# A change to a kernel

A Trainium2 kernel in raw Bass. Each change is traced through the code before it is run; then its result is given, and at the end why.

## The inputs

From the reference program:

~~~python
D_MODEL = 1024
BATCH = 1
SEQ = 256
DEPTH = 2
HEAD_DIM = 64
BLOCK = 128
A_Q_HEADS = 8
A_KV_HEADS = 2
A_WINDOW = 128
B_Q_HEADS = 8
B_KV_HEADS = 2
CMP_LEN = 32
CMP_STRIDE = 16
CMP_HIDDEN = 128
SLC_LEN = 64
N_SLC = 16
N_LOCAL_SLC = 2
B_WINDOW = 512
D_FF = 2816
CONV_WIDTH = 3
ROPE_THETA = 10000.0
EPS = 1e-6
TINY = 1e-30
A_WIDTH = A_Q_HEADS * HEAD_DIM
A_KV_WIDTH = A_KV_HEADS * HEAD_DIM
B_WIDTH = B_Q_HEADS * HEAD_DIM
B_KV_WIDTH = B_KV_HEADS * HEAD_DIM
N_NSA_GATES = 3 * B_Q_HEADS
IN_SIZES = (A_WIDTH, A_KV_WIDTH, A_KV_WIDTH,
            B_WIDTH, B_KV_WIDTH, B_KV_WIDTH, B_KV_WIDTH, B_KV_WIDTH, B_KV_WIDTH, B_KV_WIDTH,
            N_NSA_GATES, D_MODEL, D_MODEL)
IN_COLS = sum(IN_SIZES)
MIX_WIDTH = D_MODEL
ATTN_HEADS = 8
ATTN_HEAD_DIM = 64
ATTN_DIM = ATTN_HEADS * ATTN_HEAD_DIM
CONV_DIM = D_MODEL // 4
POOL_WINDOWS = (2, 4, 8, 16)
N_POOL_GROUPS = len(POOL_WINDOWS)
POOL_DIM = D_MODEL // 4
POOL_GD = POOL_DIM // N_POOL_GROUPS
Q_BLOCK = 128
def setup_inputs(seed=0):
    out = dict(first_inputs(seed))
    for name, value in second_inputs(seed + 1).items():
        if name != "x":
            out[name + "_2"] = value
    return out
def setup_inputs(seed=0):
    import zlib
    import numpy as np
    out = dict(_drawn_inputs(seed))
    spreads = {}
    factors = {'cmp_b1': 4.194, 'ffn_conv_b': 3.927, 'pool_scale_2': 4.378}
    for name, (base, spread) in spreads.items():
        noise = np.random.default_rng([zlib.crc32(name.encode()), seed]).standard_normal(out[name].shape)
        drawn = base * np.exp(spread * noise) if base else spread * noise
        out[name] = __import__('jax').numpy.asarray(drawn.astype(out[name].dtype))
    for name, factor in factors.items():
        out[name] = (out[name] * factor).astype(out[name].dtype)
    return out
~~~

## The kernel

This version passes the check below. Parts that the changes do not touch are left out, as marked.

~~~python
from contextlib import ExitStack
import numpy as np
import concourse.bass as bass
from concourse import mybir
F32 = mybir.dt.float32
F32R = mybir.dt.float32r
I32 = mybir.dt.int32
ALU = mybir.AluOpType
ACT = mybir.ActivationFunctionType
AX_X = mybir.AxisListType.X
ds = bass.ds
P = 128
S = 256
D = 1024
KD = D // P
DEPTH = 2
FF = 2816
KF = FF // P
HD = 64
# ... lines 20 to 22 left out
SCALE = HD ** -0.5
# ... lines 24 to 28 left out
HALF = 512
TWO_PI = 2.0 * np.pi
PI_A = 6.28125
PI_B = float(np.float32(np.round((TWO_PI - PI_A) * 2.0 ** 20) / 2.0 ** 20))
# ... lines 33 to 38 stand in the diff
for _k, _w in CONST.items():
    CONST_AT[_k] = (_n, _w)
    _n += _w
CONST_COLS = _n
def host_constants():
    c = np.zeros((P, CONST_COLS), np.float32)
    def put(name, a):
        at, w = CONST_AT[name]
        c[:, at:at + w] = np.asarray(a, np.float32).reshape(P, w)
    i = np.arange(P)
    put("ident", np.eye(P))
# ... lines 50 to 69 left out
RINGP = 5
class Plan:
# ... lines 72 to 82 left out
    def token_major(self, groups, skew):
        n, c0, base = len(groups), self.chunks, self.passes
        def done(i, th):
            return base + i + 1 + (skew if th and i >= n - skew else 0)
        for i, (_, ks) in enumerate(groups):
            self.size.append(len(ks) * HALF)
            self.free.append(("pass", done(i, 1)))
        self.chunks += n
        self.passes += n + skew
        return dict(c=c0, groups=groups, skew=skew, late=n - skew < n // 2, half=(done(n // 2 - 1, 0), done(n // 2 - 1, 1)),
                    last=(done(n - 1, 0), done(n - 1, 1)))
# ... lines 94 to 97 left out
        return self.token_major([(dh, list(range(x, y))) for dh in range(2) for x, y in zip(cuts, cuts[1:])], 3)
    def out(self):
        return self.token_major([(dh, list(range(x, x + 4))) for dh in range(2) for x in (0, 4)], 3)
    def first_block(self):
# ... lines 102 to 108 left out
        p["mix_tile"] = [t for kind, _, _, t in p["branch"] if kind == "mix"]
# ... lines 110 to 112 left out
    def second_block(self):
        p = {"up": [self.up()], "down": [self.down()]}
        p["in"] = [self.wide(2) for _ in range(10)]
        p["out"] = self.out()
        p["up"].append(self.up())
# ... lines 118 to 123 stand in the diff
VALS = [5, 13, 15]
KEYS = [(4, KA), (12, KS), (14, KW)]
UNITS = [(g, qb, hs) for g in range(2) for qb, hs in
         ((0, [4 * g + r for r in range(4)]), (1, [4 * g, 4 * g + 1]), (1, [4 * g + 2, 4 * g + 3]))]
MAPS = [(u, 0) for u in range(6)] + [(u, b) for u in range(6) for b in (1, 2)]
LAST_MAP = list(range(6)) + [7 + 2 * u for u in range(6)]
def build(nc, a, out):
    ctx = ExitStack()
    top = [(nc.sbuf_base + 31) // 32 * 32]
    def sb(name, shape, dt=F32, at=None):
        size = (int(np.prod(shape[1:])) * 4 + 31) // 32 * 32
        if at is None:
            at = top[0]
            top[0] += size
        return nc.alloc_sbuf_tensor_at(name, list(shape), dt, offset=at), at, at + size
# ... lines 139 to 141 left out
    hsA = sb("hsA", [P, KD, 2 * S], F32R)[0]
    hsB, hsB_at, hsB_end = sb("hsB", [P, KD, 2 * S], F32R)
# ... lines 144 to 147 left out
    low, low_at, _ = sb("low", [P, 4, S])
    ns = sb("ns", [P, 2, 8])[0]
    cq, cq_at, _ = sb("cq", [P, 2, S])
# ... lines 151 to 154 left out
    nones = sb("nones", [P, P])[0]
    col = sb("col", [P, 2])[0]
    vecT = sb("vecT", [P, 20])[0]
# ... lines 158 to 170 left out
    VC = sb("VC", [16, 2, HD], at=cq_at)[0]
    H = sb("H", [P, 2, D], at=hsB_at)[0]
    GS = sb("GS", [48, 2 * S], at=hsB_at)[0]
    RH = sb("RH", [P, 2, 16, 60], F32R, at=hsB_at + 8192)[0]
    wg = sb("wg", [P, DEPTH, KD, 24], at=hsB_at + 8192)[0]
    HC = sb("HC", [P, 2, 30], at=hsB_at + 8192 + 7680)[0]
# ... lines 177 to 183 stand in the diff
        assert w[0] <= ws_end, (name, w[0], ws_end)
        return h
    U1 = ws("U1", [P, 16, S])
    QR = ws("QR", [P, 4, S])
    KSW = ws("KSW", [P, 3, S])
    rows_at = w[0]
    PB = ws("PB", [P, RINGP, 512])
    PC = sb("PC", [P, 2, 8, 16], at=w[0])[0]
    PT = ws("PT", [P, 2, 512])
    SGE = ws("SGE", [P, 6, S])
    w[0] = ws_at
    SG = ws("SG", [P, 4, S])
    TA = ws("TA", [P, 4, S])
    MX = ws("MX", [P, 2, S])
    MS = ws("MS", [P, KD, 2 * S], F32R)
# ... lines 199 to 207 stand in the diff
    ones = sb("ones", [1, P], at=ws_at + 4 * D)[0]
    w[0] = rows_at
    rows = ws("rows", [P, 6, P])
    posi = ws("posi", [P, S], I32)
    ang = ws("ang", [P, 6, S])
    assert top[0] <= nc.sbuf_usable_end, (top[0], nc.sbuf_usable_end)
    PCT = U1[0:16, 8:16, :].rearrange("p (n j) t -> p n (j t)", n=4)
    bank = [ctx.enter_context(nc.psum_tensor(f"bank{n}", [P, 512], F32)) for n in range(8)]
    def C(name):
        at, n = CONST_AT[name]
        return const[:, at:at + n]
    ident = C("ident")
    B1, PSC, CV2 = 0, 4, 8
    def sem(name):
        return ctx.enter_context(nc.semaphore(name))
    landed = [sem(f"landed{n}") for n in range(RAW)]
    whi_ready, wlo_ready = sem("whi_ready"), sem("wlo_ready")
    rows_in, params_in, wg_in, consts_in, ident_in, masks_in = sem("rows_in"), sem("params_in"), sem("wg_in"), sem("consts_in"), sem("ident_in"), sem("masks_in")
    x_in, g1_in, g2_in = [sem("x_in0"), sem("x_in1")], sem("g1_in"), sem("g2_in")
    cleared, angles_ready, tables_ready, params_ready = sem("cleared"), sem("angles_ready"), sem("tables_ready"), sem("params_ready")
    rows_t, rows_out, out_done = sem("rows_t"), sem("rows_out"), sem("out_done")
    act_seq, dve_seq, pool_seq = sem("act_seq"), sem("dve_seq"), sem("pool_seq")
    sum_ready, low_ready, tile_out, pass_done = sem("sum_ready"), sem("low_ready"), sem("tile_out"), sem("pass_done")
    ss_ready, bias_ready, r_ready = sem("ss_ready"), sem("bias_ready"), sem("r_ready")
    yg_ready, x_ready, h_ready, ht_ready = sem("yg_ready"), sem("x_ready"), sem("h_ready"), sem("ht_ready")
    hi_ready, hs_ready = sem("hi_ready"), sem("hs_ready")
    wg_hi, wg_split, gates_part, gates_copied = sem("wg_hi"), sem("wg_split"), sem("gates_part"), sem("gates_copied")
    cur_ready, gain_ready = sem("cur_ready"), sem("gain_ready")
    gates_sum, gates_ready = sem("gates_sum"), sem("gates_ready")
    swap_ready, swap_used = sem("swap_ready"), sem("swap_used")
    cosmul_ready, rope_done, kswap_done = sem("cosmul_ready"), sem("rope_done"), sem("kswap_done")
    vt_ready, vt_out = sem("vt_ready"), sem("vt_out")
    cmp_in, cmp_hi, cmp_rhs, cmp_hid = sem("cmp_in"), sem("cmp_hi"), sem("cmp_rhs"), sem("cmp_hid")
    cmp_kv, cmp_kv_out = sem("cmp_kv"), sem("cmp_kv_out")
    cmp_z, cmp_x, cmp_e, cmp_p = sem("cmp_z"), sem("cmp_x"), sem("cmp_e"), sem("cmp_p")
    cmp_t, cmp_t_out = sem("cmp_t"), sem("cmp_t_out")
    scores_ready, nmax_ready, exp_ready, inv_ready = sem("scores_ready"), sem("nmax_ready"), sem("exp_ready"), sem("inv_ready")
    probs_ready, pt_ready, pt_out, pv_done = sem("probs_ready"), sem("pt_ready"), sem("pt_out"), sem("pv_done")
# ... lines 246 to 252 stand in the diff
    sc_ready, pool_in, pool_sum = sem("sc_ready"), sem("pool_in"), sem("pool_sum")
    block = ctx.enter_context(nc.Block())
    def parts(c):
# ... lines 256 to 299 left out
        return bank[EXTRA[t] if t in EXTRA else PLACED.get(t, t % 4)]
# ... lines 301 to 311 left out
    def z_bank(h):
        return bank[(4, 5, 2, 3)[h % 4]]
    class Seq:
        def __init__(self, eng, s):
            self.eng, self.s, self.n = eng, s, 0
        def link(self, ins):
            self.n += 1
            ins.then_inc(self.s, 1)
            self.eng.wait_ge(self.s, self.n)
    @block.sync
    def _(sp):
# ... lines 323 to 341 left out
        def panel(c, w_, c0):
            v = w_[:, c0:c0 + 256].rearrange("(k p) n -> p k n", p=P)
            d = raw[:, c % RAW, :].rearrange("p (k n) -> p k n", n=256)
            load(c, [(d[:, x:x + 4], v[:, x:x + 4]) for x in (0, 4)])
# ... lines 346 to 350 left out
        def token_major(stage, w_):
            for i, (dh, ks) in enumerate(stage["groups"]):
                c, n = stage["c"] + i, len(ks)
                v = w_[ks[0] * P:(ks[0] + n) * P, half(dh)].rearrange("(k p) n -> p k n", p=P)
                d = raw[:, c % RAW, 0:n * HALF].rearrange("p (k n) -> p k n", n=HALF)
                load(c, [(d[:, x:y], v[:, x:y]) for x, y in ((0, n // 2), (n // 2, n))])
        at = CONST_AT["mask_cmp"][0]
# ... lines 358 to 360 left out
        for L, p in enumerate(PLAN.one):
# ... lines 362 to 387 left out
            for j, (c, _) in enumerate(p["up"]):
# ... lines 389 to 391 left out
            token_major(p["down"], a["ffn_w_down"][L])
        for L, p in enumerate(PLAN.two):
            n = 2 * DEPTH + 3 * L
            def ffn(f, n_):
                for j, (c, _) in enumerate(p["up"][f]):
                    two(c, [a[nm][L, f, :, j * P:j * P + P] for nm in ("ffn_w_gate_2", "ffn_w_up_2")])
                    if j == 6:
                        gains(n_)
# ... lines 400 to 406 stand in the diff
            ffn(1, n + 3)
        for th in range(2):
            sp.wait_ge(x_ready, x_at(LAST, th, 1))
# ... lines 410 to 412 left out
    def _(act):
        seq = Seq(act, act_seq)
        cut, squares = [0], [0]
        def f(out_, in_, func, **kw):
            if func == ACT.Copy:
                return nc.scalar.activation(out_, in_, func, **kw)
            kw.setdefault("bias", 0.0)
            kw.setdefault("scale", 1.0)
            return nc.scalar.activation(out_, in_, func, **kw)
        def split_to(c, part=1):
            while cut[0] < min(2 * c + part + 1, 2 * PLAN.chunks):
# ... lines 424 to 429 left out
                f(whi[c_ % RING][:, x:y], raw[:, c_ % RAW, x:y], ACT.Copy).then_inc(whi_ready, 1)
        def low_copy(t, n=S, scale=1.0):
            act.wait_ge(sum_ready, t + 1)
            if t in EXTRA:
                act.wait_ge(tile_out, t - 3)
            f(low[:, t % 4, 0:n], tile_bank(t)[:, n:2 * n], ACT.Copy, scale=scale).then_inc(low_ready, 1)
# ... lines 436 to 446 left out
        def rsqrt(n, th, which, factor):
# ... lines 448 to 451 left out
            f(ns[:, th, k + 3:k + 4], ns[:, th, k + 3:k + 4], ACT.Exp, scale=-0.5).then_inc(r_ready, 1)
# ... lines 453 to 471 left out
        def high(n, th):
            for dh in range(2):
                act.wait_ge(ht_ready, h_at(n, th, dh))
                hT = y_bank(th, dh)[:, :].rearrange("p (k t) -> p k t", t=P)
                f(hsA[:, 4 * dh:4 * dh + 4, th * P:th * P + P], hT, ACT.Copy).then_inc(hi_ready, 1)
        def token_major(n, tiles):
            stage = STAGES[n - 1]
            steps = len(stage["groups"])
            for i in range(steps - stage["skew"] + 1):
                split_to(stage["c"] + i + 3)
                if i == min(steps // 2, steps - stage["skew"]):
                    act.preload_act_table_set("natural_log_exp_and_others")
                    act.wait_ge(tile_out, tiles)
                    first_square(n, 0)
                    if not stage["late"]:
                        first_square(n, 1)
            return stage["c"] + steps - stage["skew"] + 4
# ... lines 489 to 505 left out
        for L, p in enumerate(PLAN.one):
            n0, t0 = 2 * L, p["in"][0][1]
            in_cs = [c for c, _ in p["in"]] + [p[k][n][0] for n in range(2) for k in ("early", "cmp")]
            for c in range(12):
# ... lines 510 to 548 left out
                if c in (9, 11):
                    n = c // 2 - 4
                    act.wait_ge(tile_out, p["cmp"][n][1] + 1)
                    f(HC[:, n, :], HC[:, n, :], ACT.Gelu_apprx_tanh,
                      bias=vecT[:, B1 + 2 * L + n:B1 + 2 * L + n + 1]).then_inc(cmp_hid, 1)
# ... lines 554 to 563 left out
            done = len(MAPS) * L
            for i in range(len(MAPS) + SKEW + 3):
# ... lines 566 to 583 left out
                if 0 <= m < len(MAPS):
                    act.wait_ge(pt_ready, done + m + 1)
                    if m >= 2:
                        act.wait_ge(pv_done, done + m - 1)
                    f(PT[:, m % 2, :], bank[6 + m % 2][:, :], ACT.Copy).then_inc(pt_out, 1)
                if i < len(MAPS):
# ... lines 590 to 592 left out
                    s_ = st[:, i % RINGP]
                    act.wait_ge(nmax_ready, done + i + 1)
# ... lines 595 to 602 left out
            def sigmoids(j):
                g_ = gate_place(j)
                for n in range(2):
                    f(g_[:, n, :], g_[:, n, :], ACT.Sigmoid).then_inc(sg_ready, 1)
            for j in range(EARLY):
                if 0 < j < 3:
                    low_copy(p["fill"] + 1 + j)
                if j == 0:
                    act.wait_ge(tile_out, fourth + 2)
                sigmoids(j)
            def mixed_hi(x):
                for m in range(2):
                    j = 2 * x + m
                    act.wait_ge(mix_ready, 8 * L + j + 1)
                    f(MS[:, j, 0:S], MX[:, m, :], ACT.Copy).then_inc(mix_hi, 1)
            for n_, (kind, x, c, t) in enumerate(p["branch"]):
# ... lines 619 to 624 left out
                if kind == "gate":
                    act.wait_ge(tile_out, t + 2)
# ... lines 627 to 633 left out
            for j, (c, t) in enumerate(p["up"]):
# ... lines 635 to 642 left out
                for n in range(2):
                    act.wait_ge(tile_out, t + n + 1)
# ... lines 645 to 647 left out
                    f(CB[:, s, n, :], UB[:, s, n, 2:S + 2], ACT.Identity,
                      scale=convT[:, 2, k:k + 1], bias=convT[:, 3, k:k + 1]).then_inc(c0_ready, 1)
# ... lines 650 to 653 left out
        for L, p in enumerate(PLAN.two):
            n0 = 2 * DEPTH + 3 * L
            def ffn(k, n_):
                hid0 = KF * (DEPTH + 2 * L + k)
                act.preload_act_table_set("silu_and_others")
                for j, (c, t) in enumerate(p["up"][k]):
# ... lines 660 to 662 left out
                    act.wait_ge(tile_out, t + 1)
                    if j >= 2:
                        act.wait_ge(hid_ready, hid0 + j - 1)
                    f(CB[:, j % 2, 0, :], UB[:, j % 2, 0, 2:S + 2], ACT.Silu).then_inc(act_ready, 1)
                    split_to(c + 3, 1)
# ... lines 668 to 673 stand in the diff
                    low_copy(t + k, scale=SCALE if n < 2 else 1.0)
                for q in range(4):
                    if (8 + q) // 2 + 1 == n:
                        act.wait_ge(vt_ready, 3 * DEPTH + 4 * L + q + 1)
# ... lines 678 to 710 stand in the diff
    @block.vector
    def _(dve):
        seq = Seq(dve, dve_seq)
        v = nc.vector
        cut = [0]
        def split_to(c, part=1):
            while cut[0] < min(2 * c + part + 1, 2 * PLAN.chunks):
# ... lines 718 to 721 left out
                v.tensor_tensor(wlo[c_ % RING][:, x:y], raw[:, c_ % RAW, x:y], whi[c_ % RING][:, x:y].bitcast(F32), ALU.subtract)\
                    .then_inc(wlo_ready, 1)
        def tile_sum(t, dst, n=S, scale=1.0):
            b = t % 4
            dve.wait_ge(low_ready, t + 1)
            if scale == 1.0:
                v.tensor_tensor(dst, tile_bank(t)[:, 0:n], low[:, b, 0:n], ALU.add).then_inc(tile_out, 1)
            else:
                v.scalar_tensor_tensor(dst, tile_bank(t)[:, 0:n], scale, low[:, b, 0:n], ALU.mult, ALU.add).then_inc(tile_out, 1)
        def bias(n, th, which, factor):
            dve.wait_ge(ss_ready, ss_at(n, th, 2 * which))
            k = 4 * which
            v.tensor_scalar(ns[:, th, k + 2:k + 3], ns[:, th, k:k + 1], factor / D, factor * EPS, ALU.mult, ALU.add).then_inc(bias_ready, 1)
        def gained(n, th, dh):
            v.tensor_tensor(H[:, th, half(dh)], y_bank(th, dh)[:, :], G1[:, half(dh)], ALU.mult).then_inc(yg_ready, 1)
# ... lines 737 to 743 left out
        def norm(n, next_c):
            for th in range(2):
# ... lines 746 to 749 left out
                for dh in range(2):
                    v.scalar_tensor_tensor(X[:, th, half(dh)], H[:, th, half(dh)], ns[:, th, 3:4], X[:, th, half(dh)],
                                           ALU.mult, ALU.add).then_inc(x_ready, 1)
# ... lines 753 to 764 left out
        def scaled(n, th):
# ... lines 766 to 770 left out
            for dh in range(2):
                v.scalar_tensor_tensor(H[:, th, half(dh)], X[:, th, half(dh)], ns[:, th, 7:8],
                                       G2[:, half(dh)] if n else bank[6 + dh][:, :], ALU.mult, ALU.mult).then_inc(h_ready, 1)
# ... lines 774 to 780 left out
        def token_major(n):
            stage = STAGES[n - 1]
            steps = len(stage["groups"])
            for i in range(steps - stage["skew"] + 1):
                split_to(stage["c"] + i + 3)
                if i == min(steps // 2, steps - stage["skew"]):
                    first_gains(n, (0,) if stage["late"] else (0, 1))
            return stage["c"] + steps - stage["skew"] + 4
# ... lines 789 to 833 left out
        for L, p in enumerate(PLAN.one):
            n0, t0 = 2 * L, p["in"][0][1]
# ... lines 836 to 844 left out
            def cmp_build(n):
# ... lines 846 to 848 left out
                for g in range(2):
                    src = U1[HD * g:HD * g + HD, KCB + n, :].rearrange("p (c l) -> p l c", l=16)
                    for par in range(2):
                        for h in range(2):
                            ins = v.tensor_tensor(
# ... lines 854 to 898 left out
            for qb in range(2):
                for par in range(2):
                    ins = v.tensor_tensor(PC[:, qb, par:8:2, 0:N_CMP], z[par][:, qb, :, 0:N_CMP],
# ... lines 902 to 917 left out
            done = len(MAPS) * L
            for i in range(len(MAPS) + SKEW + 3):
# ... lines 920 to 923 left out
                if i < len(MAPS):
# ... lines 925 to 928 left out
                    s_ = st[:, i % RINGP]
# ... lines 930 to 937 left out
                    if br == 0:
                        seq.link(ins)
                        ins = v.tensor_tensor(s_[:, 2, 0:nh], s_[:, 0, 0:nh], sink[:, L, hd], ALU.add)
                    ins.then_inc(nmax_ready, 1)
                m = i - 1
                if 0 <= m < len(MAPS):
# ... lines 944 to 946 left out
                    s_ = st[:, m % RINGP]
# ... lines 948 to 952 left out
                    v.reciprocal(s_[:, 3, 0:nh], s_[:, 1, 0:nh]).then_inc(inv_ready, 1)
# ... lines 954 to 956 left out
                if m in LAST_MAP:
# ... lines 958 to 960 left out
                    v.tensor_tensor(dst(1), src, dst(0).bitcast(F32), ALU.subtract).then_inc(o_done, 1)
            def mixed_lo(x):
                for m in range(2):
                    j = 2 * x + m
                    dve.wait_ge(mix_hi, 8 * L + j + 1)
                    v.tensor_tensor(MS[:, j, S:2 * S], MX[:, m, :], MS[:, j, 0:S].bitcast(F32), ALU.subtract).then_inc(mix_split, 1)
# ... lines 967 to 991 left out
            dve.wait_ge(ht_ready, h_at(n0 + 1, 1, 1))
            seq.link(v.memset(UB[:, :, :, 0:2], 0.0))
            def conv(j):
                y = CB[:, j % 2]
                for k in (1, 0):
                    for n in range(2):
# ... lines 998 to 1002 left out
                        ins = v.scalar_tensor_tensor(y[:, n, :], UB[:, j % 2, n, k:S + k], convT[:, k, at:at + 1], y[:, n, :],
# ... lines 1004 to 1020 left out
        for L, p in enumerate(PLAN.two):
            n0 = 2 * DEPTH + 3 * L
            def ffn(k, n_):
                hid0 = KF * (DEPTH + 2 * L + k)
                for j, (c, t) in enumerate(p["up"][k]):
                    if j >= 2:
                        dve.wait_ge(hid_ready, hid0 + j - 1)
                    for n in range(2):
                        tile_sum(t + n, UB[:, j % 2, n, 2:S + 2])
                    split_to(c + 3)
                nxt = token_major(n_)
                norm(n_, nxt)
            ffn(0, n0 + 1)
# ... lines 1034 to 1060 stand in the diff
    @block.gpsimd
    def _(pool):
        seq = Seq(pool, pool_seq)
        g_ = nc.gpsimd
        def product(hid0, j, other, t=None):
# ... lines 1066 to 1068 left out
            if t is not None:
                pool.wait_ge(tile_out, t + 2)
# ... lines 1071 to 1074 left out
            g_.tensor_tensor(dst[:, S:2 * S], HB[:, j % 2, :], dst[:, 0:S].bitcast(F32), ALU.subtract).then_inc(hid_ready, 1)
        def pin(dst, src, s_):
            pool.dma_start(dst, src).then_inc(s_, 16)
# ... lines 1078 to 1098 left out
        for L, p in enumerate(PLAN.one):
            t0 = p["in"][0][1]
            for r, t in enumerate(ROPE):
                pool.wait_ge(tile_out, t0 + t + 1)
                if r >= 2:
                    pool.wait_ge(rope_done, 11 * L + r - 1)
                g_.tensor_tensor(cq[:, r % 2, :], U1[:, PLACE[t], :], cosT[:, :], ALU.mult).then_inc(cosmul_ready, 1)
# ... lines 1106 to 1118 left out
            for j in range(KD):
# ... lines 1120 to 1122 left out
                pool.wait_ge(tile_out, p["mix_tile"][q] + mix_order(q).index((m, 1)) + 1)
                g_.tensor_tensor(TA[:, 2 * m, :], TA[:, 2 * m, :], sg[:, 0, :], ALU.mult)
                seq.link(g_.tensor_tensor(TA[:, 2 * m + 1, :], TA[:, 2 * m + 1, :], sg[:, 1, :], ALU.mult))
                if j >= 2:
                    pool.wait_ge(mix_split, 8 * L + j - 1)
                g_.tensor_tensor(MX[:, m, :], TA[:, 2 * m, :], TA[:, 2 * m + 1, :], ALU.add).then_inc(mix_ready, 1)
# ... lines 1129 to 1131 left out
        for L, p in enumerate(PLAN.two):
            def ffn(k):
                for j, (_, t) in enumerate(p["up"][k]):
                    product(KF * (DEPTH + 2 * L + k), j, UB[:, j % 2, 1, 2:S + 2], t)
# ... lines 1136 to 1157 stand in the diff
                for k in range(2 + 2 * n):
                    w_ = 1 << k
                    seq.link(g_.tensor_tensor(PS[:, k + 1, 16:], PS[:, k, 16:], PS[:, k, 16 - w_:16 + S - w_], ALU.add))
                d = PS[:, 0, 16:]
                cnt = C("count").rearrange("p (n c) -> p n c", n=2)
                for hf in range(2):
                    rr = slice(HD * hf, HD * hf + HD)
                    sm = PS[rr, 1 + 2 * n + hf, 16:]
                    seq.link(g_.tensor_scalar(d[rr, :], sm, C("width")[rr, n:n + 1], 1.0, ALU.mult, ALU.mult))
# ... lines 1167 to 1172 stand in the diff
        mm = nc.tensor.matmul
        g32 = dict(skip_group_check=True)
        def chunk_here(c):
            pe.wait_ge(wlo_ready, 2 * c + 2)
        def tile(t, c, ks, beside=None, n=S):
            out_, slot = tile_bank(t), c % RING
            assert t not in EXTRA
            if t >= 4:
                pe.wait_ge(tile_out, t - 3)
            for x, (at, rhs) in enumerate(ks):
                def high():
                    return mm(out_[:, 0:2 * n], whi[slot][:, at:at + P], rhs[:, 0:2 * n], start=x == 0, stop=False, **g32)
# ... lines 1185 to 1212 left out
        def enter(n, chunks, at):
            def both(k, th):
                return hsA[:, k, :].rearrange("p (x t) -> p x t", x=2)[:, :, th * P:th * P + P]
            for c, t in chunks:
                pe.wait_ge(whi_ready, 2 * c + 2)
                for dh in range(2):
                    pe.wait_ge(hs_ready, h_at(n, 0, dh))
                    for m in range(2):
                        if dh == 0 and t + m >= 4 and t + m not in EXTRA:
                            pe.wait_ge(tile_out, t + m - 3)
# ... lines 1223 to 1251 left out
        def token_major(n, src, waits=None, insert=None):
            stage = STAGES[n - 1]
            groups, skew, c0 = stage["groups"], stage["skew"], stage["c"]
            steps, k_end = len(groups), groups[-1][1][-1]
            def products(i, th, ks=None):
                dh, mine = groups[i]
                s = (c0 + i) % RING
                y = y_bank(th, dh)[:, :]
                for x, k in enumerate(mine):
                    if ks is not None and k not in ks:
                        continue
                    if waits is not None and th == 0 and dh == 0:
                        pe.wait_ge(*waits(k))
                    hi, lo = src[:, k, th * P:th * P + P], src[:, k, S + th * P:S + th * P + P]
                    mm(y, hi, whi[s][:, x * HALF:x * HALF + HALF], start=k == 0, stop=False, **g32)
                    mm(y, lo, whi[s][:, x * HALF:x * HALF + HALF], start=False, stop=False, **g32)
                    ins = mm(y, hi, wlo[s][:, x * HALF:x * HALF + HALF], start=False, stop=k == k_end, **g32)
                return ins
            for i in range(steps - skew):
                chunk_here(c0 + i)
                for th in range(2):
                    ins = products(i, th)
                ins.then_inc(pass_done, 1)
            for i in range(steps - skew, steps):
                chunk_here(c0 + i)
                products(i, 0).then_inc(pass_done, 1)
            for i in range(steps - skew, steps):
                if i < steps - 1 or n == LAST:
                    products(i, 1).then_inc(pass_done, 1)
                else:
                    ks = groups[i][1]
                    ins = products(i, 1, ks[:insert])
                    if insert < len(ks):
                        transposes(n, 0)
                        ins = products(i, 1, ks[insert:])
                    ins.then_inc(pass_done, 1)
# ... lines 1288 to 1294 left out
        for L, p in enumerate(PLAN.one):
            n0, t0 = 2 * L, p["in"][0][1]
# ... lines 1297 to 1317 left out
            for c in range(9):
# ... lines 1319 to 1331 left out
                if c == 5:
                    pe.wait_ge(gates_copied, L + 1)
                    for b in range(2):
                        g_ = bank[4][:, 24 * b:24 * b + 24]
# ... lines 1336 to 1390 left out
            done = len(MAPS) * L
# ... lines 1392 to 1394 left out
            for i in range(len(MAPS) + SKEW + 1):
                if i < len(MAPS):
# ... lines 1397 to 1403 left out
                    for x, h in enumerate(hs):
                        r = HD * (h % 2)
                        q_ = (QR if br else U1)[r:r + HD, h // 2, qb * P:qb * P + P]
                        k_ = (U1[r:r + HD, (KA, KS, KW)[br], 0:keys] if h % 2 == g else KSW[r:r + HD, br, 0:keys])
# ... lines 1408 to 1421 left out
                if 0 <= m < len(MAPS):
                    nh = len(UNITS[MAPS[m][0]][2])
                    nk = 4 // nh
                    pe.wait_ge(probs_ready, done + m + 1)
                    if m < 2:
                        pe.wait_ge(cmp_t_out, 4 * L + m + 3)
                    else:
                        pe.wait_ge(pt_out, done + m - 1)
# ... lines 1430 to 1435 left out
                if 0 <= m < len(MAPS):
# ... lines 1437 to 1441 left out
                    pe.wait_ge(pt_out, done + m + 1)
                    if m < 2:
                        pe.wait_ge(tile_out, fourth + 2)
# ... lines 1445 to 1460 left out
                if m >= 0:
                    if m == 0:
                        pe.wait_ge(nmax_ready, done + len(MAPS))
# ... lines 1464 to 1478 left out
        for L, p in enumerate(PLAN.two):
            n0 = 2 * DEPTH + 3 * L
# ... lines 1481 to 1486 left out
            for n, ct in enumerate(p["in"]):
                if n == 0:
                    enter(n0 + 1, p["in"][:3], in_panel)
                elif n > 2:
                    two_tiles(ct, in_panel)
                for q in range(4):
                    if (8 + q) // 2 + 1 == n:
                        pe.wait_ge(tile_out, p["in"][0][1] + 8 + q + 1)
                        if q >= 2:
                            pe.wait_ge(vt_out, 3 * DEPTH + 4 * L + q - 1)
                        for b in range(2):
                            ins = nc.tensor.transpose(bank[6 + q % 2][:, b * P:b * P + P], U2[:, 8 + q, b * P:b * P + P], ident)
# ... lines 1499 to 1539 stand in the diff
N_PARAMS = 1 + 2 * 5
INPUTS = ["x", "positions", "attn_pre_gain", "attn_post_gain", "ffn_pre_gain", "ffn_post_gain", "w_in", "attn_sinks",
          "cmp_pos_emb", "cmp_w1", "cmp_b1", "cmp_w2", "w_branch_a", "w_branch_b", "w_out", "ffn_w_up", "ffn_conv_w",
          "ffn_conv_b", "ffn_w_down", "norm_g_2", "ffn_w_gate_2", "ffn_w_up_2", "ffn_w_down_2", "w_in_2", "conv_w_2",
# ... lines 1544 to 1556 left out
~~~

## The check

Each version is built for the chip and then run in the instruction-level simulator with its race detector on. The run must end, and the outputs must be finite and agree with the reference within bounds. A version can fail by a data race, a semaphore race, a deadlock, NaN or inf, wrong values, a read of memory that it has not written, or a refusal by the build. The simulator fills memory that was never written with NaN and refuses most reads of bytes that still belong to an earlier tile.

## Change 1, to the kernel above

~~~diff
--- before.py
+++ after.py
@@ -33,6 +33,7 @@
 PI_C = float(np.float32(TWO_PI - PI_A - PI_B))
 ROUND = 12582912.0
 PI_MAX = 3.1415925
+Z_MAX = 20.0
 CONST = {"ident": 128, "swap": 128, "ntri": 128, "stick": 128, "mask_a": 256, "mask_c": 256, "pair": 24,
          "mask_cmp": 32, "count": 32, "width": 2, "freq": 1, "sign": 1}
 CONST_AT, _n = {}, 0
@@ -118,6 +119,7 @@
         p["down"].append(self.down())
         return p
 PLAN = Plan()
+PANELS = [0, 1, 2, 3, 4, 5, 9, 8, 7, 6]
 QA, KA, KS, KW, VW, QB, KCB, VCB, VA, VS = 0, 4, 5, 6, 7, 8, 12, 13, 14, 15
 PLACE = [QA, QA + 1, QA + 2, QA + 3, KA, VA, QB, QB + 1, QB + 2, QB + 3, KCB, VCB, KS, VS, KW, VW]
 ROPE = [0, 1, 2, 3, 4, 6, 7, 8, 9, 12, 14]
@@ -177,7 +179,9 @@
     UB, _, ub_end = sb("UB", [P, 2, 2, S + 2], at=hsB_at)
     CB, _, cb_end = sb("CB", [P, 2, 2, S], at=ub_end)
     HB, _, hb_end = sb("HB", [P, 2, S], at=cb_end)
-    assert hb_end <= hsB_end
+    identR, _, id_end = sb("identR", [P, P], F32R, at=hb_end)
+    stickR, _, stick_end = sb("stickR", [P, 2, P], F32R, at=id_end)
+    assert stick_end <= hsB_end
     w = [ws_at]
     def ws(name, shape, dt=F32):
         h, _, w[0] = sb(name, shape, dt, at=w[0])
@@ -199,9 +203,8 @@
     w[0] = ws_at
     U2 = ws("U2", [P, 20, S])
     V2 = ws("V2", [P, 2, 512])
-    SPA = ws("SPA", [P, 2, 384])
-    SPB = ws("SPB", [P, 2, 384])
-    AB = ws("AB", [P, 2, 384])
+    SP = ws("SP", [P, 4, 384])
+    AB = ws("AB", [P, 4, 384])
     CU = ws("CU", [P, 2, S + 2])
     PS = ws("PS", [P, 5, S + 16])
     gain0 = sb("gain0", [1, D], at=ws_at)[0]
@@ -246,7 +249,8 @@
     o_hi, o_done = sem("o_hi"), sem("o_done")
     sg_ready, mix_ready, mix_hi, mix_split = sem("sg_ready"), sem("mix_ready"), sem("mix_hi"), sem("mix_split")
     c0_ready, conv_ready, act_ready, hid_ready = sem("c0_ready"), sem("conv_ready"), sem("act_ready"), sem("hid_ready")
-    z_ready, ln_ready, sp_ready = sem("z_ready"), sem("ln_ready"), sem("sp_ready")
+    z_ready, min_ready, ln_ready, sp_ready = sem("z_ready"), sem("min_ready"), sem("ln_ready"), sem("sp_ready")
+    stick_in = sem("stick_in")
     cum_ready, ab_ready = sem("cum_ready"), sem("ab_ready")
     stick_pv, stick_hi, stick_done = sem("stick_pv"), sem("stick_hi"), sem("stick_done")
     side_hi, side_done = sem("side_hi"), sem("side_done")
@@ -400,7 +404,7 @@
                 token_major(p["down"][f], a["ffn_w_down_2"][L, f])
             ffn(0, n + 1)
             for s, (c, _) in enumerate(p["in"]):
-                panel(c, a["w_in_2"][L], s * 256)
+                panel(c, a["w_in_2"][L], PANELS[s] * 256)
                 if s == 6:
                     gains(n + 2)
             token_major(p["out"], a["w_out_2"][L])
@@ -668,6 +672,11 @@
                 nxt = token_major(n_, p["up"][k][-1][1] + 2)
                 norm(n_, nxt)
             ffn(0, n0 + 1)
+            if L == 0:
+                f(identR[:, :], ident, ACT.Copy)
+                for x in range(2):
+                    ins = f(stickR[:, x, :], C("stick"), ACT.Copy)
+                ins.then_inc(stick_in, 1)
             for n, (c, t) in enumerate(p["in"]):
                 split_to(c + 3)
                 for k in range(2):
@@ -678,33 +687,40 @@
                         f(V2[:, :, q * P:(q + 1) * P], bank[6 + q % 2][:, 0:S].rearrange("p (b k) -> p b k", k=P), ACT.Copy)\
                             .then_inc(vt_out, 1)
             act.preload_act_table_set("natural_log_exp_and_others")
-            for i in range(8 + 3):
-                if i < 8:
-                    act.wait_ge(z_ready, 8 * L + i + 1)
-                    if i >= 2:
-                        act.wait_ge(sp_ready, 8 * L + i - 1)
-                    s_ = SPA[:, i % 2, :]
-                    seq.link(f(s_, z_bank(i)[:, 0:384], ACT.Abs))
-                    seq.link(f(s_, s_, ACT.Exp, scale=-1.0))
-                    f(s_, s_, ACT.Ln, bias=col[:, 1:2]).then_inc(ln_ready, 1)
-                h = i - 1
-                if 0 <= h < 8:
-                    act.wait_ge(cum_ready, 8 * L + h + 1)
-                    if h >= 2:
-                        act.wait_ge(stick_pv, 8 * L + h - 1)
-                    f(AB[:, h % 2, :], z_bank(h)[:, 0:384], ACT.Exp).then_inc(ab_ready, 1)
-                h = i - 3
-                if 0 <= h < 8:
-                    act.wait_ge(stick_pv, 8 * L + h + 1)
-                    r = HD * (h % 2)
-                    f(hsA[r:r + HD, h // 2, 0:S], bank[6 + h % 2][0:HD, 0:S], ACT.Copy).then_inc(stick_hi, 1)
-            for n in range(2):
-                act.wait_ge(sc_ready, 2 * L + n + 1)
-                f(hsA[:, 4 + n, 0:S], U2[:, 12 + n, :], ACT.Copy).then_inc(side_hi, 1)
-            for n in range(2):
+            def logs(h):
+                s_ = SP[:, h % 4, :]
+                act.wait_ge(min_ready, 8 * L + h + 1)
+                seq.link(f(s_, s_, ACT.Exp))
+                f(s_, s_, ACT.Ln, bias=col[:, 1:2]).then_inc(ln_ready, 1)
+            def sticks(h):
+                act.wait_ge(cum_ready, 8 * L + h + 1)
+                f(AB[:, h % 4, :], z_bank(h)[:, 0:384], ACT.Exp).then_inc(ab_ready, 1)
+            def heads_hi(s):
+                act.wait_ge(stick_pv, 4 * L + s + 1)
+                f(hsA[:, s, 0:S], bank[6 + s % 2][:, 0:S], ACT.Copy).then_inc(stick_hi, 1)
+            def pooled_hi(n):
                 act.wait_ge(pool_sum, 2 * L + n + 1)
                 k = PSC + 2 * L + n
                 f(hsA[:, 6 + n, 0:S], bank[n][:, 0:S], ACT.Copy, scale=vecT[:, k:k + 1]).then_inc(side_hi, 1)
+            def conv_hi(n):
+                act.wait_ge(sc_ready, 2 * L + n + 1)
+                f(hsA[:, 4 + n, 0:S], U2[:, 12 + n, :], ACT.Copy).then_inc(side_hi, 1)
+            for h in range(8):
+                logs(h)
+                if h >= 2:
+                    sticks(h - 2)
+                if h == 5:
+                    heads_hi(0)
+                if h == 7:
+                    heads_hi(1)
+            sticks(6)
+            for n in range(2):
+                pooled_hi(n)
+            sticks(7)
+            heads_hi(2)
+            for n in range(2):
+                conv_hi(n)
+            heads_hi(3)
             nxt = token_major(n0 + 2, p["up"][1][0][1])
             norm(n0 + 2, nxt)
             ffn(1, n0 + 3)
@@ -1034,27 +1050,42 @@
             for n, (c, t) in enumerate(p["in"]):
                 split_to(c + 3)
                 for k in range(2):
-                    tile_sum(t + k, U2[:, 2 * n + k, :], scale=SCALE if n < 2 else 1.0)
-            for i in range(8 + 3):
-                h = i
-                if 0 <= h < 8:
-                    dve.wait_ge(ln_ready, 8 * L + h + 1)
-                    v.scalar_tensor_tensor(SPB[:, h % 2, :], z_bank(h)[:, 0:384], 0.0, SPA[:, h % 2, :],
-                                           ALU.max, ALU.add).then_inc(sp_ready, 1)
-                h = i - 3
-                if 0 <= h < 8:
-                    dve.wait_ge(stick_hi, 8 * L + h + 1)
-                    r = HD * (h % 2)
-                    v.tensor_tensor(hsA[r:r + HD, h // 2, S:2 * S], bank[6 + h % 2][0:HD, 0:S],
-                                    hsA[r:r + HD, h // 2, 0:S].bitcast(F32), ALU.subtract).then_inc(stick_done, 1)
-            for n in range(2):
+                    tile_sum(t + k, U2[:, 2 * PANELS[n] + k, :], scale=SCALE if n < 2 else 1.0)
+            def clamped(h):
+                dve.wait_ge(z_ready, 8 * L + h + 1)
+                v.tensor_scalar(SP[:, h % 4, :], z_bank(h)[:, 0:384], Z_MAX, None, ALU.min).then_inc(min_ready, 1)
+            def softplus(h):
+                dve.wait_ge(ln_ready, 8 * L + h + 1)
+                v.tensor_tensor(SP[:, h % 4, :], z_bank(h)[:, 0:384], SP[:, h % 4, :], ALU.max).then_inc(sp_ready, 1)
+            def heads_lo(s):
+                dve.wait_ge(stick_hi, 4 * L + s + 1)
+                v.tensor_tensor(hsA[:, s, S:2 * S], bank[6 + s % 2][:, 0:S], hsA[:, s, 0:S].bitcast(F32), ALU.subtract)\
+                    .then_inc(stick_done, 1)
+            def pooled_lo(n):
                 dve.wait_ge(side_hi, 4 * L + n + 1)
-                v.tensor_tensor(hsA[:, 4 + n, S:2 * S], U2[:, 12 + n, :], hsA[:, 4 + n, 0:S].bitcast(F32), ALU.subtract).then_inc(side_done, 1)
-            for n in range(2):
-                dve.wait_ge(side_hi, 4 * L + n + 3)
                 k = PSC + 2 * L + n
                 v.scalar_tensor_tensor(hsA[:, 6 + n, S:2 * S], bank[n][:, 0:S], vecT[:, k:k + 1],
                                        hsA[:, 6 + n, 0:S].bitcast(F32), ALU.mult, ALU.subtract).then_inc(side_done, 1)
+            def conv_lo(n):
+                dve.wait_ge(side_hi, 4 * L + n + 3)
+                v.tensor_tensor(hsA[:, 4 + n, S:2 * S], U2[:, 12 + n, :], hsA[:, 4 + n, 0:S].bitcast(F32), ALU.subtract)\
+                    .then_inc(side_done, 1)
+            for h in range(4):
+                clamped(h)
+            for h in range(8):
+                softplus(h)
+                if 2 <= h < 6:
+                    clamped(h + 2)
+                if h == 5:
+                    heads_lo(0)
+                if h == 7:
+                    heads_lo(1)
+            for n in range(2):
+                pooled_lo(n)
+            heads_lo(2)
+            for n in range(2):
+                conv_lo(n)
+            heads_lo(3)
             nxt = token_major(n0 + 2)
             norm(n0 + 2, nxt)
             ffn(1, n0 + 3)
@@ -1136,22 +1167,9 @@
                 pool.wait_ge(hid_ready, KF * (DEPTH + 2 * L + k + 1))
             ffn(0)
             pool.wait_ge(params_ready, 1)
-            pool.wait_ge(tile_out, p["in"][-1][1] + 2)
+            pool.wait_ge(tile_out, p["in"][6][1] + 2)
             seq.link(g_.memset(CU[:, :, 0:2], 0.0))
             seq.link(g_.memset(PS[:, :, 0:16], 0.0))
-            for n in range(2):
-                gb, y, t = U2[:, 12 + n, :], U2[:, 14 + n, :], U2[:, 16 + n, :]
-                def tap(k):
-                    at = CV2 + 6 * L + 2 * k + n
-                    return vecT[:, at:at + 1]
-                seq.link(g_.tensor_tensor(CU[:, n, 2:S + 2], y, t, ALU.mult))
-                g_.tensor_scalar(y, CU[:, n, 0:S], tap(0), 1.0, ALU.mult, ALU.mult)
-                seq.link(g_.tensor_scalar(t, CU[:, n, 1:S + 1], tap(1), 1.0, ALU.mult, ALU.mult))
-                seq.link(g_.tensor_tensor(y, y, t, ALU.add))
-                seq.link(g_.tensor_scalar(t, CU[:, n, 2:S + 2], tap(2), 1.0, ALU.mult, ALU.mult))
-                seq.link(g_.tensor_tensor(y, y, t, ALU.add))
-                g_.tensor_tensor(gb, gb, y, ALU.mult).then_inc(sc_ready, 1)
-                pool.wait_ge(sc_ready, 2 * L + n + 1)
             for n in range(2):
                 p_ = U2[:, 18 + n, :]
                 seq.link(g_.tensor_copy(PS[:, 0, 16:], p_))
@@ -1167,6 +1185,22 @@
                     seq.link(g_.tensor_tensor(d[rr, 0:16], sm[:, 0:16], cnt[rr, n, :], ALU.mult))
                 g_.tensor_tensor(p_, d, p_, ALU.subtract).then_inc(pool_in, 1)
                 pool.wait_ge(pool_in, 2 * L + n + 1)
+            pool.wait_ge(tile_out, p["in"][8][1] + 2)
+            for n in range(2):
+                y, t = U2[:, 14 + n, :], U2[:, 16 + n, :]
+                def tap(k):
+                    at = CV2 + 6 * L + 2 * k + n
+                    return vecT[:, at:at + 1]
+                seq.link(g_.tensor_tensor(CU[:, n, 2:S + 2], y, t, ALU.mult))
+                g_.tensor_scalar(y, CU[:, n, 0:S], tap(0), 1.0, ALU.mult, ALU.mult)
+                seq.link(g_.tensor_scalar(t, CU[:, n, 1:S + 1], tap(1), 1.0, ALU.mult, ALU.mult))
+                seq.link(g_.tensor_tensor(y, y, t, ALU.add))
+                seq.link(g_.tensor_scalar(t, CU[:, n, 2:S + 2], tap(2), 1.0, ALU.mult, ALU.mult))
+                seq.link(g_.tensor_tensor(y, y, t, ALU.add))
+            pool.wait_ge(tile_out, p["in"][9][1] + 2)
+            for n in range(2):
+                g_.tensor_tensor(U2[:, 12 + n, :], U2[:, 12 + n, :], U2[:, 14 + n, :], ALU.mult).then_inc(sc_ready, 1)
+            pool.wait_ge(sc_ready, 2 * L + 2)
             ffn(1)
     @block.tensor
     def _(pe):
@@ -1499,41 +1533,58 @@
                         ins.then_inc(vt_ready, 1)
             pe.wait_ge(vt_out, 3 * DEPTH + 4 * L + 4)
             pe.wait_ge(tile_out, p["in"][-1][1] + 2)
-            stick = C("stick")
             done = 8 * L
-            for i in range(8 + 2):
-                if i < 8:
-                    r = HD * (i % 2)
-                    q_, k_ = U2[r:r + HD, i // 2, :], U2[r:r + HD, 4 + i // 2, :]
-                    b_ = z_bank(i)
-                    if i >= 4:
-                        pe.wait_ge(ab_ready, done + i - 3)
+            if L == 0:
+                pe.wait_ge(stick_in, 1)
+            def logits(s):
+                pair = [(z_bank(h), U2[HD * (h % 2):HD * (h % 2) + HD, s, :], U2[HD * (h % 2):HD * (h % 2) + HD, 4 + s, :])
+                        for h in (2 * s, 2 * s + 1)]
+                if s >= 2:
+                    pe.wait_ge(ab_ready, done + 2 * s - 2)
+                for b_, q_, k_ in pair:
                     mm(b_[:, 0:S], k_[:, 0:P], q_, start=True, stop=False, **g32)
+                for b_, q_, k_ in pair:
                     mm(b_[:, S:S + P], k_[:, P:S], q_[:, P:S], start=False, stop=False, **g32)
-                    mm(b_[:, 0:P], ident, stick, start=False, stop=False, **g32)
-                    mm(b_[:, S:S + P], ident, stick, start=False, stop=False, **g32).then_inc(z_ready, 1)
-                h = i - 1
-                if 0 <= h < 8:
-                    b_, s_ = z_bank(h), SPB[:, h % 2, :]
-                    pe.wait_ge(sp_ready, done + h + 1)
-                    mm(b_[:, 0:S], C("ntri"), s_[:, 0:S], start=False, stop=False, **g32)
-                    mm(b_[:, S:S + P], C("ntri"), s_[:, S:S + P], start=False, stop=False, **g32)
-                    mm(b_[:, P:S], nones[:, :], s_[:, S:S + P], start=False, stop=True, **g32).then_inc(cum_ready, 1)
-                h = i - 2
-                if 0 <= h < 8:
-                    pe.wait_ge(ab_ready, done + h + 1)
-                    if h >= 2:
-                        pe.wait_ge(stick_done, done + h - 1)
-                    b_ = bank[6 + h % 2]
-                    mm(b_[0:HD, 0:S], V2[:, 0, h * HD:h * HD + HD], AB[:, h % 2, 0:S], start=True, stop=False, **g32)
-                    mm(b_[0:HD, P:S], V2[:, 1, h * HD:h * HD + HD], AB[:, h % 2, S:S + P], start=False, stop=True, **g32)\
-                        .then_inc(stick_pv, 1)
+                for b_, _, _ in pair:
+                    mm(b_[:, :].rearrange("p (x t) -> p x t", x=2)[:, :, 0:P], identR[:, :], stickR[:, :, :],
+                       start=False, stop=False, **g32).then_inc(z_ready, 1)
+            def sums(h):
+                b_, s_ = z_bank(h), SP[:, h % 4, :]
+                pe.wait_ge(sp_ready, done + h + 1)
+                mm(b_[:, 0:S + P], C("ntri"), s_, start=False, stop=False, **g32)
+                mm(b_[:, P:S], nones[:, :], s_[:, S:S + P], start=False, stop=True, **g32).then_inc(cum_ready, 1)
+            def values(s):
+                b_ = bank[6 + s % 2]
+                pe.wait_ge(ab_ready, done + 2 * s + 2)
+                if s >= 2:
+                    pe.wait_ge(stick_done, 4 * L + s - 1)
+                for e in range(2):
+                    h = 2 * s + e
+                    mm(b_[HD * e:HD * e + HD, 0:S], V2[:, 0, h * HD:h * HD + HD], AB[:, h % 4, 0:S], start=True, stop=False, **g32)
+                for e in range(2):
+                    h = 2 * s + e
+                    ins = mm(b_[HD * e:HD * e + HD, P:S], V2[:, 1, h * HD:h * HD + HD], AB[:, h % 4, S:S + P],
+                             start=False, stop=True, **g32)
+                ins.then_inc(stick_pv, 1)
+            logits(0)
+            logits(1)
             for n in range(2):
                 pe.wait_ge(pool_in, 2 * L + n + 1)
                 mm(bank[n][:, 0:S], poolw[:, L, n, :], U2[:, 18 + n, :], start=True, stop=True, **g32).then_inc(pool_sum, 1)
-            pe.wait_ge(stick_done, done + 8)
-            pe.wait_ge(side_done, 4 * L + 4)
-            token_major(n0 + 2, hsA, None, 2)
+            for h in range(3):
+                sums(h)
+            logits(2)
+            values(0)
+            sums(3)
+            sums(4)
+            logits(3)
+            values(1)
+            sums(5)
+            sums(6)
+            values(2)
+            sums(7)
+            values(3)
+            token_major(n0 + 2, hsA, lambda k: (stick_done, 4 * L + k + 1) if k < 4 else (side_done, (4 * L + k - 1, 4 * L + k - 5)[k > 5]), 2)
             ffn(1, n0 + 3)
     ctx.close()
 N_ROWS = 3 + 4 + 2
~~~

### Trace

1. Hunks in order.
- `Z_MAX = 20.0`: constant.
- `PANELS`: panel order, 6..9 reversed.
- `identR`, `stickR`: F32R, placed in `hsB` after `HB`.
- `SPA`/`SPB` become `SP` [P,4,384]; `AB` becomes four slots.
- Semaphores `min_ready` and `stick_in` added.
- Sync: panel s loads columns `PANELS[s]*256`.
- ACT: copies into `identR`/`stickR` at L == 0; loop becomes `logs`, `sticks`, `heads_hi`, `pooled_hi`, `conv_hi`.
- DVE: `clamped`, `softplus`, `heads_lo`, `pooled_lo`, `conv_lo`; the `tile_sum` destination is permuted.
- Pool: pooling first, convolution second, three `tile_out` waits.
- PE: pairs of heads, one 384-column sum, a [128, S] output bank per pair, per-k waits in `token_major`.

2. Space. `UB` is 4128 bytes, `CB` 4096, `HB` 2048, so `hb_end` is at 10272; `identR` ends at 10784 and `stickR` at 11808, below 16384. In `ws`: 20480 + 4096 + 6144 + 6144 + 2080 + 5440 = 44384 bytes. The limit `ws_end` is left out. The first-block layout already takes 44032, and a hidden buffer of 22 x 512 fp32 would be 45056, but its declaration is not printed. No refusal can be derived.

3. Do `identR`/`stickR` survive to L = 1? Printed aliases over 10272..11808 are `RH` and the whole of `hsB`; `wg` ends at 9728, and `H` ends at 8192. `RH` is compression work of the first block. Second-block FFN uses `UB`, `CB`, `HB`, all below 10272. No printed second-block line writes there. PE waits `stick_in` 1 at L = 0; the inc sits on the third ACT copy, and the Trainium skill's TensorE page gives ScalarE a strict FIFO queue, so the earlier two copies precede it.

4. Panels. Positions 6,7,8,9 land in U2 rows 18-19, 16-17, 14-15, 12-13. Pool waits for `in[6]` + 2 and reads 18, 19: present. It waits for `in[8]` + 2 and reads 14..17: present. It waits for `in[9]` + 2 and reads 12, 13: present. Value transposes use rows 8..11, from unmoved positions 4 and 5, at n = 5 and 6. `SCALE` for n < 2 is unmoved on both engines.

5. Pool's own hazards. `y` is written unlinked from `CU`, then `t` is linked, which drains both before `y + t`. The final gate multiply follows a linked `y`. The `sc_ready` wait of 2L + 2 closes before `ffn(1)`. Clearing `PS` earlier still follows sums of input tiles, whose matmuls follow PE's down projection of `ffn(0)`.

6. Logits. Heads 0,1 use banks 4,5 and heads 2,3 banks 2,3. `start=True` on columns 0:256 clears the bank's bits; columns 256:384 are then overwritten. The view `(x t)`, x=2, sliced 0:P, names columns 0..127 and 256..383, exactly the two old stick targets; `stickR` supplies 2 x 128 columns. Both operands are F32R, written as F32R by ACT. Rounding a mask constant is harmless where it is merely large; its definition is not printed.

7. Softplus. The new form is max(z, ln(1 + exp(min(z, 20)))). For z = 30 this gives 30; for z = 0 it gives 0.693; for a masked huge negative z it gives max(z, 0) = 0. It equals the old expression to rounding. The exp input is bounded, so no overflow. `col[:, 1:2]` is still the bias of one.

8. Trips for deadlock. PE issues `logits(0)`, `logits(1)`: `z_ready` 4. DVE clamps 0..3. Pooling matmuls wait `pool_in`, which needs only input tiles. `sums(0..2)` need `sp_ready` 3, supplied by `logs(0..2)` and `softplus(0..2)`. But DVE's `clamped(4)` follows `softplus(2)` and needs `z_ready` 5: `logits(2)` needs `ab_ready` 2, given by `sticks(0)`, `sticks(1)` after `cum_ready` 2. Closed. Middle: `sums(3)`, `sums(4)` need `sp_ready` 5, then `logits(3)` needs `ab_ready` 4. `sticks(3)` follows `logs(5)`, which needs `min_ready` 6; `clamped(5)` needs `z_ready` 6, already given by `logits(2)`. `clamped(6)` follows `softplus(4)`, so `sp_ready` 5 is already out and `logits(3)` can run. Last: `values(2)` needs `ab_ready` 6 and `stick_done` 4L+1, from `heads_hi(0)`/`heads_lo(0)`. `sums(7)` gives `cum_ready` 8, `sticks(7)` gives `ab_ready` 8, and `values(3)` needs `stick_done` 4L+2. ACT's `pooled_hi` before `sticks(7)` waits on matmuls PE issued long before. No cycle.

9. Slot reuse. `clamped(4)` overwrites SP slot 0, last read by PE in `sums(0)`; `z_ready` 5 comes from `logits(2)`, after it. `clamped(6)` overwrites slot 2, read by `sums(2)`; the same argument holds with `logits(3)`. `sticks(4)` overwrites AB slot 0, read by `values(0)`: it waits `cum_ready` 5, and `sums(4)` follows `values(0)`. `sticks(6)` overwrites AB slot 2, read by `values(1)`: `cum_ready` 7 follows it. `logits(2)` overwrites banks 4,5 after both exps read them, and DVE's reads precede `cum_ready`.

10. `values`: does the start of the second head destroy the first head's partial sum? Head e = 0 writes partitions 0..63, head e = 1 writes 64..127. The Trainium skill's PSUM page limits clearing to the bank times the 32-partition quadrants written, so quadrants 0,1 keep their bits when 2,3 are cleared. The later P:S products add. The inc is on the last matmul, and matmuls complete in program order by the TensorE page. `bank[6 + s % 2]` reuse for s = 2 and 3 is guarded by `stick_done`. All 128 partitions are written before `heads_hi` reads them.

11. Removed waits: PE no longer waits for all of `stick_done` and `side_done`. The lambda gives, at L = 0, stick 1,2,3,4 for k 0..3, then side 3,4,1,2 for k 4..7. `side_done` order is pooled (rows 6,7) then conv (rows 4,5): matches. Half 1 products of a group come after half 0's waits, so they are covered.

12. The first output bank `y_bank(0, 0)` may now be started after `stick_done` 4L+1. DVE's `pooled_lo` may still read banks 0,1, and pairs of heads 2,3 may still be read in banks 6,7. A clash arises only if that bank is 0, 1, 6 or 7. PE has `ab_ready` 8, so banks 2..5 are idle. `y_bank` itself is left out. Its use for transposes while `scaled` reads gain in `bank[6 + dh]`, and while tiles use banks 0..3, fits 4,5 for half 0. Half 1 starts after `stick_done` 4L+4, and `heads_lo(3)` is DVE's last attention instruction, so even banks 6,7 are free by then.

13. `hsA` writes follow PE work that came after the input projections, through `stick_pv` and `pool_sum`. `conv_hi` comes later on ACT.

14. Weighing: no fault follows from printed lines. The riskiest new access is the early start of `y_bank(0, 0)`, closed by the `ab_ready` 8 wait in `values(3)` if the bank is 4. Next is the paired `start=True` in one bank, closed by the quadrant rule. Unprinted space limits remain a smaller doubt. The forecast is that the version should pass.

Verdict before the run: it passes the check (chance of passing: 82 in 100).

### Result

The version passed the check. It also gave the right result on a Trainium2 chip.

## Why change 1 passed

A near version deadlocked:

~~~text
DeadlockException: Deadlock detected!
simulate(): machine quiescent with 64 timeline(s) still parked — deadlock:
  core 0 I-16406: parked on SemWait { wait: SyncWait { sync_type: semaphore, id: 186, ant_name: Some("sp_ready"), wait_mode: sem_ge_imm, wait_value: Some(3), wait_reg: None }, receive_overhead_ns: 29 }
  core 0 I-3405: parked on SemWait { wait: SyncWait { sync_type: semaphore, id: 184, ant_name: Some("min_ready"), wait_mode: sem_ge_imm, wait_value: Some(5), wait_reg: None }, receive_overhead_ns: 8 }
[cut]
~~~

From that version to this one:

~~~diff
--- before.py
+++ after.py
@@ -1071,10 +1071,10 @@
                 v.tensor_tensor(hsA[:, 4 + n, S:2 * S], U2[:, 12 + n, :], hsA[:, 4 + n, 0:S].bitcast(F32), ALU.subtract)\
                     .then_inc(side_done, 1)
-            for h in range(3):
+            for h in range(4):
                 clamped(h)
             for h in range(8):
                 softplus(h)
-                if h + 3 < 8:
-                    clamped(h + 3)
+                if 2 <= h < 6:
+                    clamped(h + 2)
                 if h == 5:
                     heads_lo(0)
~~~

The change makes three in-order queues take turns: PE `sums(h)` and `logits(s)`, DVE `clamped(h)` and `softplus(h)`, ACT `logs(h)` and `sticks(h)`. The weak place is where DVE first asks for the third pair of heads. `clamped(4)` waits for `z_ready` 8L + 5, which `logits(2)` gives. PE issues that only after `sums(2)`, which waits for `sp_ready` 3, from `softplus(2)`. So `softplus(2)` must stand before `clamped(4)`. In this version `for h in range(4)` clamps the two pairs already issued, and `if 2 <= h < 6` with `clamped(h + 2)` puts head 4 after `softplus(2)` and head 6 after `softplus(4)`. That second position is also needed, because `logits(3)` follows `sums(4)`.

The near version clamped heads 0 to 2, then ran `clamped(h + 3)`, so `clamped(4)` followed `softplus(1)`. PE was parked on `sp_ready` 3 and ACT, in `logs(4)`, on `min_ready` 5, as the message prints. The DVE wait on `z_ready` 5 is likely among the cut lines. The rule, from the code, is that a wait must not stand ahead of an instruction on its own queue that its increment depends on.

The trace in hindsight. The forecast was right. Step 8 decided it: it placed `clamped(4)` after `softplus(2)` and `clamped(6)` after `softplus(4)`, the two orders that keep the loop open. It did not say that `softplus(2)` one place later would close the cycle. Step 2 rested on the left-out `ws_end` and a guessed 45056-byte buffer, and step 12 on the left-out `y_bank`. The pass settles that the space suffices and that the simulator found no race at the early `token_major` start. The right result on the chip is separate evidence.

To carry over. When a change interleaves stages across in-order queues, take each wait for a later pair and check that every same-queue instruction its producer depends on already stands before it, here `softplus(2)` before `clamped(4)` and `softplus(4)` before `clamped(6)`.
